# A change to a kernel

A Trainium2 kernel in Tile for eight cores. Each change is traced through the code before it is run; then its result is given, and at the end why.

## The inputs

From the reference program:

~~~python
D_MODEL = 2048
BATCH = 1
SEQ = 512
DEPTH = 2
GRID_W = 64
Q_BLOCK = 128
NORM_EPS = 1e-6
ROPE_THETA = 10000.0
NEG_INF = -1e30
A_HEADS = 8
A_DQK = 64
A_DV = 2 * A_DQK
A_WIDTH = A_HEADS * A_DV
B_HEADS = 8
B_NOPE = 128
B_ROPE = 64
B_DV = 128
B_Q_RANK = 768
B_KV_RANK = 512
B_WIDTH = B_HEADS * B_DV
C_HEADS = 8
C_DH = 128
C_WIDTH = C_HEADS * C_DH
NA_KH = 8
NA_KW = 16
D_HEADS = 8
D_KV_HEADS = 2
D_DH = 128
D_WIDTH = D_HEADS * D_DH
EVEN_SPLITS = (A_HEADS * 2 * A_DQK, A_HEADS * 2 * A_DQK, A_WIDTH, A_WIDTH,
               B_Q_RANK, B_KV_RANK, B_ROPE, B_WIDTH)
ODD_SPLITS = (C_WIDTH, C_WIDTH, C_WIDTH, C_WIDTH,
              D_HEADS * D_DH, D_KV_HEADS * D_DH, D_KV_HEADS * D_DH, D_WIDTH)
EVEN_IN = sum(EVEN_SPLITS)
ODD_IN = sum(ODD_SPLITS)
N_EVEN = (DEPTH + 1) // 2
N_ODD = DEPTH // 2
kernel_name = "hybrid_diffattn_mla_natten_axialgqa_encoder"
_drawn_inputs = setup_float32
def setup_float32(seed: int = 0) -> dict:
    key = jax.random.key(0)
    ks = jax.random.split(key, 20)
    def nrm(k, shape, scale):
        return jax.random.normal(k, shape, jnp.float32) * scale
    def gain(k, shape):
        return 1.0 + 0.02 * jax.random.normal(k, shape, jnp.float32)
    return {
        "x": nrm(ks[0], (BATCH, SEQ, D_MODEL), 1.0),
        "pre_norm": gain(ks[1], (DEPTH, D_MODEL)),
        "post_norm": gain(ks[2], (DEPTH, D_MODEL)),
        "even_w_in": nrm(ks[3], (N_EVEN, D_MODEL, EVEN_IN), D_MODEL ** -0.5),
        "even_w_out": nrm(ks[4], (N_EVEN, A_WIDTH + B_WIDTH, D_MODEL), (A_WIDTH + B_WIDTH) ** -0.5),
        "diff_lambda_q1": nrm(ks[5], (N_EVEN, A_DQK), 0.1),
        "diff_lambda_k1": nrm(ks[6], (N_EVEN, A_DQK), 0.1),
        "diff_lambda_q2": nrm(ks[7], (N_EVEN, A_DQK), 0.1),
        "diff_lambda_k2": nrm(ks[8], (N_EVEN, A_DQK), 0.1),
        "diff_subln": gain(ks[9], (N_EVEN, A_DV)),
        "mla_q_norm": gain(ks[10], (N_EVEN, B_Q_RANK)),
        "mla_w_uq": nrm(ks[11], (N_EVEN, B_Q_RANK, B_HEADS * (B_NOPE + B_ROPE)), B_Q_RANK ** -0.5),
        "mla_kv_norm": gain(ks[12], (N_EVEN, B_KV_RANK)),
        "mla_w_ukv": nrm(ks[13], (N_EVEN, B_KV_RANK, B_HEADS * (B_NOPE + B_DV)), B_KV_RANK ** -0.5),
        "odd_w_in": nrm(ks[14], (N_ODD, D_MODEL, ODD_IN), D_MODEL ** -0.5),
        "odd_w_out": nrm(ks[15], (N_ODD, C_WIDTH + D_WIDTH, D_MODEL), (C_WIDTH + D_WIDTH) ** -0.5),
        "na_rpb": nrm(ks[16], (N_ODD, C_HEADS, 2 * NA_KH - 1, 2 * NA_KW - 1), 0.1),
        "gqa_q_norm": gain(ks[17], (N_ODD, D_DH)),
        "gqa_k_norm": gain(ks[18], (N_ODD, D_DH)),
    }
def setup_float32(seed=0):
    import zlib
    import numpy as np
    out = dict(_drawn_inputs(seed))
    spreads = {}
    factors = {'diff_lambda_q1': 64.0,
     'mla_q_norm': 8.0,
     'mla_kv_norm': 8.0,
     'gqa_q_norm': 8.0,
     'gqa_k_norm': 8.0,
     'diff_lambda_k2': 3.291,
     'diff_subln': 5.172,
     'na_rpb': 6.976}
    for name, (base, spread) in spreads.items():
        noise = np.random.default_rng([zlib.crc32(name.encode()), seed]).standard_normal(out[name].shape)
        drawn = base * np.exp(spread * noise) if base else spread * noise
        out[name] = __import__('jax').numpy.asarray(drawn.astype(out[name].dtype))
    for name, factor in factors.items():
        out[name] = (out[name] * factor).astype(out[name].dtype)
    return out
def setup_inputs():
    return {k: jnp.asarray(v).astype(jnp.bfloat16) for k, v in setup_float32(0).items()}
~~~

## The kernel

This version passes the check below. Parts that the changes do not touch are left out, as marked.

~~~python
import math
import numpy as np
from concourse import mybir, bass
F32 = mybir.dt.float32
F16 = mybir.dt.float16
BF = mybir.dt.bfloat16
ACTF = mybir.ActivationFunctionType
OP = mybir.AluOpType
AX = mybir.AxisListType
GROUPS = [list(range(8))]
NBANK = {"a": 4, "s": 2, "w": 1, "o": 1}
def input_shard_spec():
    c = ("core_a", "core_b", "hbm")
    return {
        "mla_w_uq": (None, None, c),
        "mla_w_ukv": (None, None, c),
        "na_rpb": (None, c, None, None),
    }
def _consts():
    p = np.arange(128)
    ident = np.eye(128, dtype=np.float32)
    selh = (p[:, None] % 64 == p[None, :] % 64).astype(np.float32)
    sel8 = np.zeros((128, 8), np.float32)
    for r in range(64):
        sel8[r, r % 8] = 1.0
    kc = np.arange(64)[None, :]
    cc = (p % 64)[:, None]
    c0 = np.clip(cc - 8, 0, 48)
    mask = np.where((kc >= c0) & (kc < c0 + 16), 3e38, -1e30).astype(np.float32)
    flip = np.zeros((128, 64), np.float32)
    flip[np.arange(64), 63 - np.arange(64)] = 1.0
    f32 = np.concatenate([ident, selh, sel8, mask, flip], 1)
    t = np.arange(512, dtype=np.float64)
    inv = 10000.0 ** (-np.arange(32, dtype=np.float64) / 32)
    ang = t[None, :] * inv[:, None]
    cos, sin = np.cos(ang), np.sin(ang)
    tq = np.concatenate([cos, cos, -sin, sin], 0) * 192.0 ** -0.5
    cosd = np.concatenate([cos] * 4, 0)
    sind = np.concatenate([sin] * 4, 0)
    al = -np.abs(p[:, None] + 384 - np.arange(896)[None, :]).astype(np.float64)
    dupi = np.zeros((128, 128))
    dupr = np.zeros((128, 128))
    for m in range(128):
        i = m % 64
        dupi[i, m] = 1.0
        if i < 32:
            dupr[i + 32, m] = -1.0
        else:
            dupr[i - 32, m] = 1.0
    row, col = t // 64, t % 64
    ar, ac = row[:, None] * inv[None, :], col[:, None] * inv[None, :]
    dcos = np.concatenate([np.cos(ar), np.cos(ar), np.cos(ac), np.cos(ac)], 1)
    dsin = np.concatenate([-np.sin(ar), np.sin(ar), -np.sin(ac), np.sin(ac)], 1)
    dcos = dcos.reshape(4, 128, 128).transpose(1, 0, 2).reshape(128, 512)
    dsin = dsin.reshape(4, 128, 128).transpose(1, 0, 2).reshape(128, 512)
    f16 = np.concatenate([al, dupi, dupr, tq, cosd, sind, dcos, dsin], 1).astype(np.float16)
    return np.ascontiguousarray(f32), np.ascontiguousarray(f16)
def kernel(tc, ins, outs):
    nc = tc.nc
    V, S, P, T = nc.vector, nc.scalar, nc.gpsimd, nc.tensor
    ds = bass.ds
    pid = nc.partition_id()
    cf32, cf16 = _consts()
    cf32_d = nc.inline_tensor(cf32, name="cf32")
    cf16_d = nc.inline_tensor(cf16, name="cf16")
    slopes_d = nc.inline_tensor(
        np.repeat((2.0 ** (-np.arange(1, 9))).astype(np.float32)[:, None], 128, 1), name="slopes"
    )
    dq = cf16[:, 1152 + 1536:].reshape(128, 2, 4, 128)
    dq_d = nc.inline_tensor(np.ascontiguousarray(dq.transpose(2, 0, 1, 3)), name="dquart")
    NOSYNC = mybir.DependencyInfo(mybir.DependencyClass.NoSync, mybir.DependencyReason.DATA)
    SYNC = mybir.DependencyInfo(mybir.DependencyClass.Sync, mybir.DependencyReason.DATA)
    x = ins["x"]
    W0, W1 = ins["even_w_in"], ins["odd_w_in"]
    out = outs[0]
    EPS = 1e-6
    from contextlib import ExitStack
    es = ExitStack()
    with es:
        cp = es.enter_context(tc.sbuf_pool(name="cp", bufs=1))
        wp = es.enter_context(tc.sbuf_pool(name="wp", bufs=1))
        tp = es.enter_context(tc.sbuf_pool(name="tp", bufs=2))
        ps = es.enter_context(tc.psum_pool(name="ps", bufs=8))
        def bank(dt=F32, tag="w"):
            return ps.tile([128, 512 if dt == F32 else 1024], dt, name="bank" + tag, tag=tag, bufs=NBANK[tag])
        def after(ins_, other):
            tc.add_manual_dep(ins_.ins, other.ins.name, SYNC, reason="load pacing")
        xo = cp.tile([128, 1024], BF, name="xo", tag="xo")
        gpre1 = cp.tile([128, 1024], BF, name="gpre1", tag="gpre1")
        c32 = cp.tile([128, 392], F32, name="c32")
        for h in range(2):
            nc.sync.dma_start(out=xo[h * 64:(h + 1) * 64, :], in_=x[0, ds(pid * 64, 64), h * 1024:(h + 1) * 1024])
        S.dma_start(out=c32[:], in_=cf32_d[:, :])
        for h in range(2):
            S.dma_start(out=gpre1[h * 64:(h + 1) * 64, :],
                        in_=ins["pre_norm"][0:1, h * 1024:(h + 1) * 1024].broadcast_to([64, 1024]))
        def wcol(W, off, n):
            return W[0, :, ds(off, n)].rearrange("(k p) c -> p k c", p=128)
        pad = cp.tile([16, 127], BF, name="pad")
        V.memset(pad[:], 0.0)
        tt = cp.tile([64, 17, 64], BF, name="tt")
        P.memset(tt[:], 0.0)
        wcv = wp.tile([128, 16, 168], BF, name="wcv")
        wva = wp.tile([128, 16, 128], BF, name="wva")
        wqk = wp.tile([128, 16, 256], BF, name="wqk", tag="wqk")
        wg = wp.tile([128, 16, 256], BF, name="wg", tag="wg")
        nc.sync.dma_start(out=wcv[:, :, 0:96], in_=wcol(W0, pid * 96 + 4096, 96))
        nc.sync.dma_start(out=wcv[:, :, 96:160], in_=wcol(W0, pid * 64 + 4864, 64))
        nc.sync.dma_start(out=wcv[:, :, 160:168], in_=wcol(W0, pid * 8 + 5376, 8))
        paced = []
        def load(t_, src):
            paced.append(nc.sync.dma_start(out=t_, in_=src))
            return paced[-1]
        smalls = []
        def small_load(t_, src):
            smalls.append(nc.sync.dma_start(out=t_, in_=src))
        ld_k = load(wqk[:, :, 128:256], wcol(W0, pid * 128 + 1024, 128))
        nc.sync.dma_start(out=pad[0:15, 48:79], in_=ins["na_rpb"][0, 0, :, :])
        gcv = cp.tile([128, 160], BF, name="gcv")
        nc.sync.dma_start(out=gcv[:, 0:96], in_=ins["mla_q_norm"][0:1, ds(pid * 96, 96)].broadcast_to([128, 96]))
        nc.sync.dma_start(out=gcv[:, 96:160], in_=ins["mla_kv_norm"][0:1, ds(pid * 64, 64)].broadcast_to([128, 64]))
        slope = cp.tile([128, 1], F32, name="slope")
        nc.sync.dma_start(out=slope[:], in_=slopes_d[ds(pid, 1), :].rearrange("o p -> p o"))
        lam4 = cp.tile([128, 4, 64], BF, name="lam4")
        for i, nme in enumerate(("diff_lambda_q1", "diff_lambda_k1", "diff_lambda_q2", "diff_lambda_k2")):
            nc.sync.dma_start(out=lam4[:, i, :], in_=ins[nme][0:1, :].broadcast_to([128, 64]))
        subln = cp.tile([128, 128], BF, name="subln")
        nc.sync.dma_start(out=subln[:], in_=ins["diff_subln"][0:1, :].broadcast_to([128, 128]))
        c16 = cp.tile([128, cf16.shape[1]], F16, name="c16")
        nc.sync.dma_start(out=c16[:, 0:896], in_=cf16_d[:, 0:896])
        ld_q = load(wqk[:, :, 0:128], wcol(W0, pid * 128, 128))
        ld_v = load(wva[:], wcol(W0, pid * 128 + 2048, 128))
        ld_ga = load(wg[:, :, 0:128], wcol(W0, pid * 128 + 3072, 128))
        pad_d = nc.dram_tensor("rpb_pad", [16, 127], BF)
        ld_pad = nc.sync.dma_start(out=pad_d[:, :], in_=pad[:])
        ld_c = load(c16[:, 896:2688], cf16_d[:, 896:2688])
        wukv = wp.tile([128, 4, 256], BF, name="wukv")
        load(wukv[:], ins["mla_w_ukv"][0, :, :].rearrange("(p k) c -> p k c", k=4))
        wuq = wp.tile([128, 6, 256], BF, name="wuq")
# ... lines 140 to 144 left out
        small_load(tt[:, 1:16, :], bass.AP(a0.tensor, a0.offset, [[1, 64], [127, 15], [1, 64]]))
        ld_gb = load(wg[:, :, 128:256], wcol(W0, pid * 128 + 5440, 128))
        def wout(name, W, tag):
            w_ = wp.tile([128, 16, 256], BF, name=name, tag=tag)
            v_ = W[0, :, ds(pid * 256, 256)].rearrange("(k p) c -> p k c", p=128)
            for h in range(2):
                load(w_[:, h * 8:(h + 1) * 8, :], v_[:, h * 8:(h + 1) * 8, :])
            return w_
        wo1 = wout("wo1", ins["even_w_out"], "wo1")
        xr = cp.tile([128, 4, 256], BF, name="xr")
        small_load(xr[:], x[0, :, ds(pid * 256, 256)].rearrange("(t p) c -> p t c", p=128))
        gpost1 = cp.tile([128, 256], BF, name="gpost1")
        small_load(gpost1[:], ins["post_norm"][0:1, ds(pid * 256, 256)].broadcast_to([128, 256]))
        gpost2 = cp.tile([128, 256], BF, name="gpost2")
        small_load(gpost2[:], ins["post_norm"][1:2, ds(pid * 256, 256)].broadcast_to([128, 256]))
        g2row = cp.tile([2, 128], BF, name="g2row")
        small_load(g2row[:], ins["pre_norm"][1, ds(pid * 256, 256)].rearrange("(k p) -> k p", p=128))
        grp, qtr = pid // 4, pid % 4
        gkn = cp.tile([128, 2, 128], BF, name="gkn")
        small_load(gkn[:, 0, :], ins["gqa_q_norm"][0:1, :].broadcast_to([128, 128]))
        small_load(gkn[:, 1, :], ins["gqa_k_norm"][0:1, :].broadcast_to([128, 128]))
        dqt = cp.tile([128, 2, 128], F16, name="dqt")
        small_load(c16[:, 2688:3712], cf16_d[:, 2688:3712])
        small_load(dqt[:], dq_d[ds(qtr, 1), :, :, :].rearrange("o p a b -> p (o a) b"))
        w2v = wp.tile([128, 16, 256], BF, name="w2v")
        w2k = wp.tile([128, 16, 256], BF, name="w2k")
        w2c = wp.tile([128, 16, 256], BF, name="w2c")
        w2g = wp.tile([128, 16, 256], BF, name="w2g", tag="wg")
        load(w2v[:, :, 0:128], wcol(W1, pid * 128 + 2048, 128))
        load(w2v[:, :, 128:256], wcol(W1, pid * 128 + 4096, 128))
        load(w2k[:, :, 0:128], wcol(W1, grp * 128 + 5120, 128))
        n_mid = len(paced)
        load(w2k[:, :, 128:256], wcol(W1, grp * 128 + 5376, 128))
        n_early = len(paced)
# ... lines 179 to 182 left out
        wo2 = wout("wo2", ins["odd_w_out"], "wqk")
# ... lines 184 to 186 left out
        warm = cp.tile([1, 2], F32, name="warm")
# ... lines 188 to 193 left out
        def seg(n):
            a = o_[0]
            o_[0] += n
            return c16[:, a:a + n]
        alb, dupi, dupr, tq, cosd, sind, dcos, dsin = [seg(n) for n in (896, 128, 128, 512, 512, 512, 512, 512)]
        identh = cp.tile([128, 128], F16, name="identh")
        V.tensor_copy(identh[:], identf)
        mhalf = cp.tile([128, 8], F32, name="mhalf")
        P.memset(mhalf[:], -0.5)
        def powh(out_, in_, cols):
            P.tensor_tensor(out=out_, in0=in_, in1=mhalf[:, 0:cols], op=OP.pow)
        def rstd(out_, sum_, n, cols, eps=EPS):
            ms = tp.tile([128, 8], F32, name="ms", tag="ms")
            i_ = V.tensor_scalar(ms[:, 0:cols], sum_, 1.0 / n, eps, OP.mult, OP.add)
            powh(out_, ms[:, 0:cols], cols)
            return i_
        def gather(dst, src, pat, sem, **kw):
            return sem[0].remote_dma_broadcast_einops(dst, src, remote_sem=sem[1], repeat=pat, **kw)
        def gather1(pairs):
            with tc.collective(replica_groups=GROUPS, shared_outs=[p_[0] for p_ in pairs], sems=1) as cc:
                inc = 0
                for d_, s_, pat, kw in pairs:
                    inc += cc.remote_dma_broadcast_einops(d_, s_, remote_sem=cc.sems[0], repeat=pat, **kw)
                cc.wait_inc(cc.sems[0], inc, acquire=[p_[0] for p_ in pairs])
        def gather2(a, b):
            with tc.collective(replica_groups=GROUPS, shared_outs=[a[0][:], b[0][:]], sems=2) as cc:
                incs = [cc.remote_dma_broadcast_einops(d_[:], s_[:], remote_sem=cc.sems[n], repeat="R p t -> S p R t")
                        for n, (d_, s_) in enumerate((a, b))]
                for n, (d_, s_) in enumerate((a, b)):
                    cc.wait_inc(cc.sems[n], incs[n], acquire=[d_[:]])
        ssx = cp.tile([128, 2], F32, name="ssx")
        junk = tp.tile([128, 512], F16, name="junk", tag="junk")
        S.activation(junk[:], xo[:, 0:512], ACTF.Square, accum_out=ssx[:, 0:1])
        junkv = tp.tile([128, 512], F16, name="junkv", tag="junkv", bufs=1)
        V.tensor_tensor_reduce(out=junkv[:], in0=xo[:, 512:1024], in1=xo[:, 512:1024], scale=1.0, scalar=0.0,
                               op0=OP.mult, op1=OP.add, accum_out=ssx[:, 1:2])
# ... lines 230 to 232 left out
        r0 = cp.tile([128, 1], F32, name="r0")
        rstd(r0[:], pr_[:, 0:1], 2048, 1)
        h16 = cp.tile([128, 1024], F16, name="h16", tag="h16")
        hs = cp.tile([128, 4, 64, 4], F16, name="hs", tag="hs")
        HT = wp.tile([128, 4, 8, 64, 4], F16, name="HT", tag="HT")
# ... lines 238 to 245 left out
        with tc.collective(replica_groups=GROUPS, shared_outs=[HT[:]], sems=4) as cc:
# ... lines 247 to 250 left out
            for i in range(4):
                cc.wait_inc(cc.sems[i], incs[i], acquire=[HT[:, i, :, :, :]])
        def wkt(i, c):
            return (c % 2) * 8 + 2 * i + c // 2
# ... lines 255 to 269 left out
        lj = tp.tile([128, 64], F32, name="lj")
        lsum = cp.tile([128, 2], F32, name="lsum")
# ... lines 272 to 274 left out
        lexp = cp.tile([128, 2], F32, name="lexp")
        S.activation(lexp[:], lsum[:], ACTF.Exp)
        lam_init = 0.8 - 0.6 * math.exp(0.0)
        nlam = cp.tile([128, 1], F32, name="nlam")
        V.tensor_sub(nlam[:], lexp[:, 1:2], lexp[:, 0:1])
        V.tensor_scalar_add(nlam[:], nlam[:], -lam_init)
        irho = cp.tile([128, 1], F32, name="irho")
        V.tensor_scalar(irho[:], nlam[:], -1.0, None, OP.mult)
        V.tensor_tensor(out=irho[:], in0=irho[:], in1=nlam[:], op=OP.max)
        V.tensor_scalar_max(irho[:], irho[:], 1.0)
        V.reciprocal(irho[:], irho[:])
        lrs = cp.tile([128, 2], F32, name="lrs")
        V.tensor_copy(lrs[:, 0:1], irho[:])
        V.tensor_tensor(out=lrs[:, 1:2], in0=nlam[:], in1=irho[:], op=OP.mult)
        epsr = cp.tile([128, 1], F32, name="epsr")
        V.tensor_scalar(epsr[:], irho[:], irho[:], EPS, OP.mult, OP.mult)
        alt = cp.tile([128, 896], F16, name="alt")
        V.tensor_scalar(alt[:], alb, slope[:, 0:1], None, OP.mult)
        sublg = cp.tile([128, 128], F32, name="sublg")
        V.tensor_scalar_mul(sublg[:], subln[:], 0.5 * (1.0 - lam_init))
        const_es.close()
        def proj_T(w, n0, at={}):
            pp = bank(tag="a")
            for n in range(16):
                if n in at:
                    at[n]()
                i, c = n // 4, n % 4
                T.matmul(pp[:], w[:, wkt(i, c), n0:n0 + 128], HT[:, i, :, :, c], start=(n == 0), stop=(n == 15))
            return pp
        def proj_tok(w, n0, ts=range(4), pp=None):
            pp = pp or bank(tag="a")
            for t in ts:
                for i in range(4):
                    for c in range(4):
                        T.matmul(pp[:, t * 128:(t + 1) * 128], HT[:, i, 2 * t:2 * t + 2, :, c], w[:, wkt(i, c), n0:n0 + 128],
                                 start=(i + c == 0), stop=(i + c == 6))
            return pp
        def gate(pg, name, u=None):
            th = tp.tile([128, 512], F16, name="th" + name, tag="th")
            S.activation(th[:], pg[:], ACTF.Tanh, scale=0.5)
            if u is None:
                u = cp.tile([128, 512], F16, name="u" + name)
            V.scalar_tensor_tensor(out=u[:], in0=th[:], scalar=1.0, in1=pg[:], op0=OP.add, op1=OP.mult)
            return u
        ORDERED = {mybir.EngineType.PE, mybir.EngineType.Activation, mybir.EngineType.DVE}
        region = ExitStack()
        region.enter_context(tc.manual_schedule(engines=ORDERED))
        ssum = cp.tile([128, 8], F32, name="ssum")
        def latv(t, a, b):
            return latp[t // 2][:, (t % 2) * 168 + a:(t % 2) * 168 + b]
        for t in range(4):
            junk = tp.tile([128, 512], F16, name="junk", tag="junk")
            S.activation(junk[:, 0:96], latv(t, 0, 96), ACTF.Square, accum_out=ssum[:, t:t + 1])
            last_ss = S.activation(junk[:, 96:160], latv(t, 96, 160), ACTF.Square, accum_out=ssum[:, 4 + t:5 + t])
        cx = cp.tile([128, 4, 168], F16, name="cx")
        for t in range(4):
            S.activation(cx[:, t, 160:168], latv(t, 160, 168), ACTF.Copy)
        kT = cp.tile([128, 512], F16, name="kT")
        S.activation(kT[:], proj_T(wqk, 128)[:], ACTF.Copy)
        qT = cp.tile([128, 512], F16, name="qT")
        S.activation(qT[:], proj_T(wqk, 0)[:], ACTF.Copy, scale=0.125)
        sg1 = cp.tile([128, 8, 8], F32, name="sg1")
        gather1([(sg1[:], ssum[:], "R p c -> S p R c", {})])
        tot = cp.tile([128, 8], F32, name="tot")
# ... lines 339 to 341 left out
        rq = cp.tile([128, 8], F32, name="rq")
# ... lines 343 to 353 left out
        cqs = cp.tile([96, 512], F16, name="cqs")
        cks = cp.tile([72, 512], F16, name="cks")
# ... lines 356 to 360 left out
        cq = cp.tile([128, 6, 512], F16, name="cq", tag="cq")
        ckv = cp.tile([128, 4, 512], F16, name="ckv", tag="ckv")
        krg = cp.tile([64, 512], F16, name="krg")
# ... lines 364 to 366 left out
        vA = cp.tile([128, 4, 128], F16, name="vA")
        V.tensor_copy(vA[:].rearrange("p t c -> p (t c)"), proj_tok(wva, 0)[:])
        uAg = cp.tile([128, 4, 128], F16, name="uAg")
        ga = [None]
        def gate_a(n):
            ga[0] = proj_tok(wg, 0, (2 * n, 2 * n + 1), ga[0])
        def gate_a_out():
            uA = gate(ga[0], "A")
            V.tensor_tensor(out=uAg[:], in0=uA[:].rearrange("p (t c) -> p t c", t=4),
                            in1=sublg[:].unsqueeze(1).to_broadcast([128, 4, 128]), op=OP.mult)
        ogA = cp.tile([128, 512], F16, name="ogA")
        sA = [dict() for _ in range(4)]
        def a_scores(t):
            tsl = slice(t * 128, (t + 1) * 128)
            mx = tp.tile([128, 2], F32, name="mx", tag="mx", bufs=5)
            sm = tp.tile([128, 2], F32, name="sm", tag="sm", bufs=5)
            pr = []
            for m in range(2):
                pS = bank(tag="s")
                T.matmul(pS[:], qT[m * 64:(m + 1) * 64, tsl], kT[m * 64:(m + 1) * 64, :], start=True, stop=True)
                sb = tp.tile([128, 512], F32, name="sS", tag="sS%d" % m)
                V.tensor_tensor_reduce(out=sb[:], in0=pS[:], in1=alt[:, 384 - 128 * t:896 - 128 * t], scale=-1.0,
                                       scalar=3e38, op0=OP.add, op1=OP.min, accum_out=mx[:, m:m + 1])
                p_ = tp.tile([128, 512], F16, name="pA", tag="pA%d" % m, bufs=3)
# ... lines 391 to 393 left out
        def a_diag(t):
            rs = tp.tile([128, 2], F32, name="rs", tag="rs", bufs=3)
            V.reciprocal(rs[:], sA[t]["sm"][:])
            dg = tp.tile([128, 2, 128], F16, name="dgA", tag="dgA")
            for m in range(2):
                V.tensor_scalar(dg[:, m, :], identh[:], rs[:, m:m + 1], lrs[:, m:m + 1], OP.mult, OP.mult)
            sA[t].update(dg=dg)
        def a_weights(t):
            pr, dg = sA[t]["pr"], sA[t]["dg"]
            pW = bank()
            for kt in range(4):
                for m in range(2):
                    T.matmul(pW[:, kt * 128:(kt + 1) * 128], pr[m][:, kt * 128:(kt + 1) * 128], dg[:, m, :],
                             start=(m == 0), stop=(m == 1))
            wT = tp.tile([128, 512], F16, name="wT", tag="wT")
            S.activation(wT[:], pW[:], ACTF.Copy)
            sA[t].update(wT=wT)
        def a_values(t):
            wT = sA[t]["wT"]
            po = bank(tag="o")
            for kt in range(4):
                T.matmul(po[:, 0:128], wT[:, kt * 128:(kt + 1) * 128], vA[:, kt, :], start=(kt == 0), stop=(kt == 3))
            so = tp.tile([128, 1], F32, name="so", tag="so", bufs=4)
            osb = tp.tile([128, 128], F32, name="osb", tag="osb", bufs=4)
            junk = tp.tile([128, 512], F16, name="junk", tag="junk")
            S.activation(junk[:, 0:128], po[:, 0:128], ACTF.Square, accum_out=so[:])
            S.activation(osb[:], po[:, 0:128], ACTF.Copy)
            sA[t].update(so=so, osb=osb)
        def a_norm(t):
            ro = tp.tile([128, 1], F32, name="ro", tag="ro", bufs=4)
            rstd(ro[:], sA[t]["so"][:], 128, 1, eps=epsr[:, 0:1])
            sA[t].update(ro=ro)
        def a_gate(t):
            og = tp.tile([128, 128], F16, name="og", tag="og", bufs=3)
            V.scalar_tensor_tensor(out=og[:], in0=sA[t]["osb"][:], scalar=sA[t]["ro"][:], in1=uAg[:, t, :], op0=OP.mult, op1=OP.mult)
            sA[t].update(og=og)
        def a_out(t):
            pt = bank(F16)
            T.transpose(pt[:, 0:128], sA[t]["og"][:], identh[:])
            S.activation(ogA[:, t * 128:(t + 1) * 128], pt[:, 0:128], ACTF.Copy)
        OTA = wp.tile([128, 8, 512], F16, name="OTA", tag="OTA")
        last_og = [None]
        def attn_T(name, smm, v, uT, bias=None):
            og_ = cp.tile([128, 512], F16, name="og" + name)
            d_ = [dict() for _ in range(4)]
            po_ = [None]
            def scores(t):
                pS = bank(tag="s")
                smm(t, pS)
                d_[t].update(pS=pS)
            def probs(t):
                pS = d_[t]["pS"]
                mx = tp.tile([128, 2], F32, name="mx" + name, tag="mx", bufs=5)
                sm = tp.tile([128, 2], F32, name="sm" + name, tag="sm", bufs=5)
                p_ = tp.tile([128, 512], F16, name="p" + name, tag="pA%d" % (t % 2), bufs=3)
                if bias is not None:
                    sb = tp.tile([128, 512], F32, name="sS" + name, tag="sS%d" % (t % 2))
                    V.tensor_tensor_reduce(out=sb[:], in0=pS[:], in1=bias(t), scale=-1.0, scalar=3e38, op0=OP.add,
                                           op1=OP.min, accum_out=mx[:, 0:1])
                    S.activation(p_[:], sb[:], ACTF.Exp, bias=mx[:, 0:1], scale=-1.0, accum_out=sm[:, 0:1])
                else:
                    V.reduce_max(mx[:, 0:1], pS[:], AX.X, negate=True)
                    S.activation(p_[:], pS[:], ACTF.Exp, bias=mx[:, 0:1], accum_out=sm[:, 0:1])
                d_[t].update(p=p_, sm=sm)
            def diag(t):
                sm = d_[t]["sm"]
                V.reciprocal(sm[:, 1:2], sm[:, 0:1])
                dg = tp.tile([128, 128], F16, name="dg" + name, tag="dg" + name)
                V.tensor_scalar(dg[:], identh[:], sm[:, 1:2], 0.5, OP.mult, OP.mult)
                d_[t].update(dg=dg)
            def weights(t):
                p_, dg = d_[t]["p"], d_[t]["dg"]
                pT = bank()
                for kt in range(4):
                    T.matmul(pT[:, kt * 128:(kt + 1) * 128], p_[:, kt * 128:(kt + 1) * 128], dg[:], start=True, stop=True)
                wT = tp.tile([128, 512], F16, name="wT" + name, tag="wT")
                S.activation(wT[:], pT[:], ACTF.Copy)
                d_[t].update(wT=wT)
            def values(t):
                wT = d_[t]["wT"]
                if t % 2 == 0:
                    po_[0] = bank(tag="o")
                o0 = (t % 2) * 128
                for kt in range(4):
                    T.matmul(po_[0][:, o0:o0 + 128], v(kt), wT[:, kt * 128:(kt + 1) * 128], start=(kt == 0), stop=(kt == 3))
                if t % 2 == 1:
                    h2 = slice((t // 2) * 256, (t // 2) * 256 + 256)
                    last_og[0] = V.tensor_tensor(out=og_[:, h2], in0=po_[0][:, 0:256], in1=uT[:, h2], op=OP.mult)
            return og_, ((0, 0, scores), (1, 0, probs), (2, 0, diag), (2, 1, weights), (3, 1, values))
        def pipeline(tasks, fill, post):
            last = max(n + t_[0][-1][0] for n, t_ in enumerate(tasks) if t_)
            for step in range(last + 1):
                for late in (0, 1):
                    for k in range(8):
                        for n, t_ in enumerate(tasks):
                            if t_ and k < len(t_[0]) and t_[0][k][1] == late and n + t_[0][k][0] == step:
                                t_[0][k][2](t_[1])
                    if late == 0:
                        for f in fill.get(step, ()):
                            f()
                for f in post.get(step, ()):
                    f()
        a_stages = ((0, 0, a_scores), (2, 0, a_diag), (2, 1, a_weights), (3, 1, a_values), (4, 1, a_norm), (5, 1, a_gate),
                    (6, 1, a_out))
        kn = cp.tile([128, 512], F16, name="kn")
        vB = cp.tile([128, 4, 128], F16, name="vB")
        kr1 = cp.tile([128, 512], F32, name="kr1", tag="xo")
        kr2 = cp.tile([128, 512], F32, name="kr2", tag="gpre1")
        kpe = cp.tile([128, 512], F16, name="kpe")
        qn = cp.tile([128, 512], F16, name="qn")
        qp = cp.tile([128, 512], F16, name="qp")
        uB = cp.tile([128, 512], F16, name="uB")
        mb = {}
        def mla_kv():
            pkn = mb["kn"] = bank(tag="a")
            for k in range(4):
                T.matmul(pkn[:], wukv[:, k, 0:128], ckv[:, k, :], start=(k == 0), stop=(k == 3))
            pv = mb["v"] = bank(tag="a")
            for t in range(4):
                for k in range(4):
                    T.matmul(pv[:, t * 128:(t + 1) * 128], ckv[:, k, t * 128:(t + 1) * 128], wukv[:, k, 128:256],
                             start=(k == 0), stop=(k == 3))
        def mla_kv_out():
            V.tensor_copy(kn[:], mb["kn"][:])
            S.activation(vB[:].rearrange("p t c -> p (t c)"), mb["v"][:], ACTF.Copy)
        def mla_rope_k():
            for nme, w_ in (("r1", dupi), ("r2", dupr)):
                mb[nme] = bank(tag="a")
                T.matmul(mb[nme][:], w_[0:64, :], krg[:], start=True, stop=True)
        def mla_rope_out():
            V.tensor_tensor(out=kr1[:], in0=mb["r1"][:], in1=cosd, op=OP.mult)
            V.tensor_tensor(out=kr2[:], in0=mb["r2"][:], in1=sind, op=OP.mult)
            P.tensor_tensor(out=kpe[:], in0=kr1[:], in1=kr2[:], op=OP.add)
        def mla_q(n):
            pq_ = mb["q%d" % n] = bank(tag="a")
            for k in range(6):
                T.matmul(pq_[:], wuq[:, k, n * 128:(n + 1) * 128], cq[:, k, :], start=(k == 0), stop=(k == 5))
        def mla_qn_out():
            S.activation(qn[:], mb["q0"][:], ACTF.Copy, scale=192.0 ** -0.5)
        def mla_qp_out():
            V.tensor_tensor(out=qp[:], in0=mb["q1"][:], in1=tq, op=OP.mult)
        gb = [None]
        def gate_b(n):
            if n == 0:
                gb[0] = bank(tag="a")
            for k in range(8 * n, 8 * n + 8):
                i, c = k // 4, k % 4
                T.matmul(gb[0][:], wg[:, wkt(i, c), 128:256], HT[:, i, :, :, c], start=(k == 0), stop=(k == 15))
        def smm_b(t, pS):
            T.matmul(pS[:], qn[:, t * 128:(t + 1) * 128], kn[:], start=True, stop=False)
            T.matmul(pS[:], qp[:, t * 128:(t + 1) * 128], kpe[:], start=False, stop=True)
        def out_half(pm, O_, wo, w0, ts, first):
            for t in ts:
                if len(pm) <= t:
                    pm.append(bank(tag="a"))
                for r in range(8):
                    m_ = T.matmul(pm[t][:, 0:256], O_[:, r, t * 128:(t + 1) * 128], wo[:, w0 + r, :],
                                  start=(first and r == 0), stop=(not first and r == 7))
            return m_
        ogB, b_stages = attn_T("B", smm_b, lambda kt: vB[:, kt, :], uB)
        pm = []
        OTB = wp.tile([128, 8, 512], F16, name="OTB", tag="OTB")
        L = lambda f, *a: (lambda: f(*a))
        pipeline([(a_stages, t) for t in range(4)] + [None] + [(b_stages, t) for t in range(4)],
                 {0: [L(gate_a, 0)], 1: [L(gate_a, 1)], 2: [mla_kv], 3: [mla_rope_k, L(mla_q, 0)], 4: [L(mla_q, 1)],
                  5: [L(gate_b, 0)], 6: [L(gate_b, 1)]},
                 {1: [gate_a_out], 2: [mla_kv_out], 3: [mla_rope_out, mla_qn_out], 4: [mla_qp_out],
                  6: [lambda: gate(gb[0], "B", uB)]})
        gather2((OTA, ogA), (OTB, ogB))
        ah = out_half(pm, OTA, wo1, 0, range(4), True)
        region.close()
        after(paced[n_mid], last_og[0])
        st1 = cp.tile([128, 16], F32, name="st1")
        for t in range(4):
            junkv = tp.tile([128, 512], F16, name="junkv", tag="junkv", bufs=1)
            xx = V.tensor_tensor_reduce(out=junkv[:, 0:256], in0=xr[:, t, :], in1=xr[:, t, :], scale=1.0, scalar=0.0,
                                        op0=OP.mult, op1=OP.add, accum_out=st1[:, 12 + t:13 + t])
            tc.add_manual_dep(xx.ins, last_og[0].ins.name, NOSYNC, reason="behind the attention")
        g2p = cp.tile([128, 2], F32, name="g2p")
        identb = cp.tile([2, 2], BF, name="identb")
        V.tensor_copy(identb[:], c32[0:2, 0:2])
        gp = bank(BF)
        gt_ = T.transpose(gp[:, 0:2], g2row[:, :], identb[:])
        tc.add_manual_dep(gt_.ins, ah.ins.name, NOSYNC, reason="behind the attention")
        V.tensor_copy(g2p[:], gp[:, 0:2])
        bh = out_half(pm, OTB, wo1, 8, range(4), False)
        mg = cp.tile([128, 4, 256], F32, name="mg", tag="mg")
        def sq(src, acc):
            junk = tp.tile([128, 512], F16, name="junk", tag="junk")
            S.activation(junk[:, 0:256], src, ACTF.Square, accum_out=acc)
        for t in range(4):
            V.tensor_tensor(out=mg[:, t, :], in0=pm[t][:, 0:256], in1=gpost1[:], op=OP.mult)
            sq(pm[t][:, 0:256], st1[:, t:t + 1])
            sq(mg[:, t, :], st1[:, 4 + t:5 + t])
            junkv = tp.tile([128, 256], F32, name="junkf", tag="junkf")
            V.tensor_tensor_reduce(out=junkv[:, 0:256], in0=mg[:, t, :], in1=xr[:, t, :], scale=1.0, scalar=0.0,
                                   op0=OP.mult, op1=OP.add, accum_out=st1[:, 8 + t:9 + t])
        flipb = cp.tile([64, 64], BF, name="flipb")
        V.tensor_copy(flipb[:], c32[0:64, 328:392])
        ttm = cp.tile([128, 16, 64], BF, name="ttm")
        for h in range(2):
            pt_ = bank()
            for par in range(2):
                fl = T.matmul(pt_[par * 64:(par + 1) * 64, :], flipb[:],
                              tt[:, 1 - par + 8 * h:9 - par + 8 * h, :], start=True, stop=True)
                tc.add_manual_dep(fl.ins, bh.ins.name, NOSYNC, reason="while the statistics are exchanged")
            V.tensor_tensor(out=ttm[:, 8 * h:8 * h + 8, :], in0=pt_[:].rearrange("p (a b) -> p a b", a=8),
                            in1=maskc.unsqueeze(1).to_broadcast([128, 8, 64]), op=OP.min)
        sg2 = cp.tile([128, 8, 16], F32, name="sg2")
        gather1([(sg2[:], st1[:], "R p c -> S p R c", {})])
        tt2 = cp.tile([128, 16], F32, name="tt2")
        V.tensor_reduce(out=tt2[:], in_=sg2[:].rearrange("p r c -> p c r"), axis=AX.X, op=OP.add)
        rm = cp.tile([128, 4], F32, name="rm")
        rstd(rm[:], tt2[:, 0:4], 2048, 4)
        q1 = cp.tile([128, 4], F32, name="q1")
        V.tensor_tensor(out=q1[:], in0=tt2[:, 4:8], in1=rm[:], op=OP.mult)
        V.scalar_tensor_tensor(out=q1[:], in0=tt2[:, 8:12], scalar=2.0, in1=q1[:], op0=OP.mult, op1=OP.add)
        V.tensor_tensor(out=q1[:], in0=q1[:], in1=rm[:], op=OP.mult)
        V.tensor_tensor(out=q1[:], in0=q1[:], in1=tt2[:, 12:16], op=OP.add)
        r2 = cp.tile([128, 4], F32, name="r2")
        ms2_ = rstd(r2[:], q1[:], 2048, 4)
        x1 = cp.tile([128, 4, 256], F32, name="x1")
        h2_ = cp.tile([128, 4, 256], F16, name="h2_", tag="h16")
        hs2 = cp.tile([128, 4, 2, 128], F16, name="hs2", tag="hs")
        HT2 = wp.tile([128, 4, 8, 2, 128], F16, name="HT2", tag="HT")
        for t in range(4):
            xi = V.scalar_tensor_tensor(out=x1[:, t, :], in0=mg[:, t, :], scalar=rm[:, t:t + 1], in1=xr[:, t, :], op0=OP.mult, op1=OP.add)
            tc.add_manual_dep(xi.ins, ms2_.ins.name, NOSYNC, reason="the norm chain first")
        for t in range(4):
            S.activation(h2_[:, t, :], x1[:, t, :], ACTF.Copy, scale=r2[:, t:t + 1])
            hp = bank(F16, tag="swso"[t])
            for k in range(2):
                T.transpose(hp[:, k * 128:(k + 1) * 128], h2_[:, t, k * 128:(k + 1) * 128], identh[:])
            V.tensor_tensor(out=hs2[:, t, :, :], in0=hp[:, 0:256].rearrange("p (k t) -> p k t", k=2),
                            in1=g2p[:].unsqueeze(2).to_broadcast([128, 2, 128]), op=OP.mult)
        with tc.collective(replica_groups=GROUPS, shared_outs=[HT2[:]], sems=4) as cc:
            incs = []
            for t in range(4):
                incs.append(cc.remote_dma_broadcast_einops(
                    HT2[:, t, :, :, :], hs2[:, t, :, :], remote_sem=cc.sems[t], repeat="R p k t -> S p R k t"))
            for t in range(4):
                cc.wait_inc(cc.sems[t], incs[t], acquire=[HT2[:, t, :, :, :]])
        KS = [(k // 2, k % 2, k) for k in range(16)]
        pvq = [bank(tag="a") for _ in range(2)]
        first2 = None
        def vq_tile(t):
            for r, kk, k in KS:
                mm_ = T.matmul(pvq[t // 2][:, (t % 2) * 256:(t % 2) * 256 + 256], HT2[:, t, r, kk, :], w2v[:, k, :],
                               start=(k == 0), stop=(k == 15))
            return mm_
        region = ExitStack()
        region.enter_context(tc.manual_schedule(engines=ORDERED))
# ... lines 646 to 648 left out
        hq = cp.tile([128, 16, 128], F16, name="hq", tag="cq")
        V.tensor_copy(hq[:], HT2[:, ds(qtr, 1), :, :, :].rearrange("p o r k t -> p (o r k) t"))
        pkv = bank(tag="a")
        for r, kk, k in KS:
            T.matmul(pkv[:, 0:256], hq[:, k, :], w2k[:, k, :], start=(k == 0), stop=(k == 15))
        vq_tile(3)
        def swap32(ap):
            return ap.rearrange("p (g b c) -> p g b c", b=2, c=32)
        def rope_tok(dst, src, cosT, sinT, n, name):
            rt = tp.tile([128, 512], F16, name="rt" + name, tag="rt", bufs=1)
            sv, sn, rv = swap32(src), swap32(sinT), swap32(rt[:, 0:n])
            V.tensor_tensor(out=rv[:, :, 0, :], in0=sv[:, :, 1, :], in1=sn[:, :, 0, :], op=OP.mult)
            V.tensor_tensor(out=rv[:, :, 1, :], in0=sv[:, :, 0, :], in1=sn[:, :, 1, :], op=OP.mult)
            r3 = tp.tile([128, 512], F16, name="r3" + name, tag="r3", bufs=1)
            V.tensor_tensor(out=r3[:, 0:n], in0=src, in1=cosT, op=OP.mult)
            V.tensor_tensor(out=dst, in0=r3[:, 0:n], in1=rt[:, 0:n], op=OP.add)
        kvs = cp.tile([128, 256], F16, name="kvs")
        ssk = tp.tile([128, 1], F32, name="ssk")
        junk = tp.tile([128, 512], F16, name="junk", tag="junk")
        S.activation(junk[:, 0:128], pkv[:, 0:128], ACTF.Square, accum_out=ssk[:])
        rk = cp.tile([128, 1], F32, name="rk")
        rstd(rk[:], ssk[:], 128, 1)
        kg = tp.tile([128, 512], F16, name="kg", tag="kg", bufs=1)
        V.scalar_tensor_tensor(out=kg[:, 0:128], in0=pkv[:, 0:128], scalar=rk[:], in1=gkn[:, 1, :], op0=OP.mult, op1=OP.mult)
        kro = tp.tile([128, 512], F16, name="kro", tag="kro")
        rope_tok(kro[:, 0:128], kg[:, 0:128], dqt[:, 0, :], dqt[:, 1, :], 128, "k")
        S.activation(kvs[:, 128:256], pkv[:, 128:256], ACTF.Copy)
        kvg = cp.tile([128, 8, 256], F16, name="kvg", tag="ckv")
        kvd = cp.tile([128, 4, 256], F16, name="kvd")
        def kv_send():
            pkT = bank(F16)
            T.transpose(pkT[:, 0:128], kro[:, 0:128], identh[:])
            S.activation(kvs[:, 0:128], pkT[:, 0:128], ACTF.Copy)
            gather1([(kvg[:], kvs[:], "R p c -> S p R c", {})])
        vC = cp.tile([128, 4, 128], F16, name="vC")
        ssq = cp.tile([128, 4], F32, name="ssq")
        rqd = cp.tile([128, 4], F32, name="rqd")
        qg = tp.tile([128, 512], F16, name="qg", tag="kg", bufs=1)
        for b in range(2):
            bv = pvq[b][:].rearrange("p (t c) -> p t c", t=2)
            S.activation(vC[:, 2 * b:2 * b + 2, :], bv[:, :, 0:128], ACTF.Copy)
            for t in (2 * b, 2 * b + 1):
                junk = tp.tile([128, 512], F16, name="junk", tag="junk")
                S.activation(junk[:, 0:128], bv[:, t % 2, 128:256], ACTF.Square, accum_out=ssq[:, t:t + 1])
        mq = tp.tile([128, 8], F32, name="mq", tag="ms")
        V.tensor_scalar(mq[:, 0:4], ssq[:], 1.0, 128.0 * EPS, OP.mult, OP.add)
        powh(rqd[:], mq[:, 0:4], 4)
        for t in range(4):
            V.scalar_tensor_tensor(out=qg[:, t * 128:(t + 1) * 128], in0=pvq[t // 2][:, (t % 2) * 256 + 128:(t % 2) * 256 + 256],
                                   scalar=rqd[:, t:t + 1], in1=gkn[:, 0, :], op0=OP.mult, op1=OP.mult)
        qro = tp.tile([128, 512], F16, name="qro", tag="kro")
        rope_tok(qro[:], qg[:], dcos, dsin, 512, "q")
        def proj2_T(w, n0, at={}):
            pp = bank(tag="a")
            for r, kk, k in KS:
                if k in at:
                    at[k]()
                T.matmul(pp[:], w[:, k, n0:n0 + 128], HT2[:, :, r, kk, :], start=(k == 0), stop=(k == 15))
            return pp
        kc = cp.tile([128, 512], F16, name="kc")
        S.activation(kc[:], proj2_T(w2c, 0, {8: kv_send})[:], ACTF.Copy)
        qd = cp.tile([128, 512], F16, name="qd")
        def qd_out():
            qdp = bank(F16)
            for t in range(4):
                T.transpose(qdp[:, t * 128:(t + 1) * 128], qro[:, t * 128:(t + 1) * 128], identh[:])
            V.tensor_copy(qd[:], qdp[:, 0:512])
        qc = cp.tile([128, 512], F16, name="qc")
        S.activation(qc[:], proj2_T(w2c, 128, {10: qd_out})[:], ACTF.Copy, scale=128.0 ** -0.5)
        V.tensor_copy(kvd[:], kvg[:, ds(grp * 4, 4), :])
        uD = cp.tile([128, 512], F16, name="uD")
        uC = cp.tile([128, 512], F16, name="uC")
        g2 = {}
        def gate2(name, n0, u, n):
            if n == 0:
                g2[name] = bank(tag="a")
            for r, kk, k in KS[8 * n:8 * n + 8]:
                T.matmul(g2[name][:], w2g[:, k, n0:n0 + 128], HT2[:, :, r, kk, :], start=(k == 0), stop=(k == 15))
        def smm_d(t, pS):
            T.matmul(pS[:], qd[:, t * 128:(t + 1) * 128], kvd[:, :, 0:128], start=True, stop=True)
        ogD, d_stages = attn_T("D", smm_d, lambda kt: kvd[:, kt, 128:256], uD)
        OTD = wp.tile([128, 8, 512], F16, name="OTD", tag="OTA")
        def smm_c(t, pS):
            T.matmul(pS[:], qc[:, t * 128:(t + 1) * 128], kc[:], start=True, stop=True)
        ogC, c_stages = attn_T("C", smm_c, lambda kt: vC[:, kt, :], uC,
                     bias=lambda t: ttm[:, 7 - 2 * t:15 - 2 * t, :].rearrange("p a b -> p (a b)"))
        OTC = wp.tile([128, 8, 512], F16, name="OTC", tag="OTB")
        pm = []
        pipeline([(d_stages, t) for t in range(4)] + [(c_stages, t) for t in range(4)],
                 {0: [L(gate2, "D", 128, uD, 0)], 1: [L(gate2, "D", 128, uD, 1)], 2: [L(gate2, "C", 0, uC, 0)],
                  3: [L(gate2, "C", 0, uC, 1)]},
                 {1: [lambda: gate(g2["D"], "D", uD)], 3: [lambda: gate(g2["C"], "C", uC)]})
        gather2((OTD, ogD), (OTC, ogC))
        out_half(pm, OTD, wo2, 8, range(4), True)
        region.close()
        out_half(pm, OTC, wo2, 0, range(4), False)
        mg2 = cp.tile([128, 4, 256], F32, name="mg2", tag="mg")
        st2 = cp.tile([128, 4], F32, name="st2")
        for t in range(4):
            sq(pm[t][:, 0:256], st2[:, t:t + 1])
            V.tensor_tensor(out=mg2[:, t, :], in0=pm[t][:, 0:256], in1=gpost2[:], op=OP.mult)
        sg3 = cp.tile([128, 8, 4], F32, name="sg3")
        gather1([(sg3[:], st2[:], "R p c -> S p R c", {})])
        tt3 = cp.tile([128, 4], F32, name="tt3")
        V.tensor_reduce(out=tt3[:], in_=sg3[:].rearrange("p r c -> p c r"), axis=AX.X, op=OP.add)
        rm2 = cp.tile([128, 4], F32, name="rm2")
        rstd(rm2[:], tt3[:], 2048, 4)
        y = cp.tile([128, 4, 256], BF, name="y")
        Y = wp.tile([128, 4, 8, 256], BF, name="Y", tag="HT")
        for t in range(4):
            V.scalar_tensor_tensor(out=y[:, t, :], in0=mg2[:, t, :], scalar=rm2[:, t:t + 1], in1=x1[:, t, :], op0=OP.mult, op1=OP.add)
        with tc.collective(replica_groups=GROUPS, shared_outs=[Y[:]], sems=4) as cc:
            incs = []
            for t in range(4):
                incs.append(cc.remote_dma_broadcast_einops(Y[:, t, :, :], y[:, t, :], remote_sem=cc.sems[t],
                                                           repeat="R p c -> S p R c"))
            for t in range(4):
                cc.wait_inc(cc.sems[t], incs[t], acquire=[Y[:, t, :, :]])
        for t in range(4):
            nc.sync.dma_start(out=out[0, t * 128:(t + 1) * 128, :], in_=Y[:, t, :, :].rearrange("p r c -> p (r c)"))
~~~

## The check

Each version is built for the chip and then run in the instruction-level simulator with its race detector on. The run must end, and the outputs must be finite and agree with the reference within bounds. A version can fail by a data race, a semaphore race, a deadlock, NaN or inf, wrong values, a read of memory that it has not written, or a refusal by the build. The simulator fills memory that was never written with NaN and refuses most reads of bytes that still belong to an earlier tile. Tile gives a tile its slot at its first write; tiles of one tag take their slots in the order in which the code first writes them, while other ready work may be reordered; a deadlock over slots is found when the kernel is built.

## Change 1, to the kernel above

~~~diff
--- before.py
+++ after.py
@@ -1,6 +1,7 @@
 import math
 import numpy as np
 from concourse import mybir, bass
+from concourse.libnrt import PhysicalAddress, get_dma_mask_from_physical, logical_to_physical_core_id
 F32 = mybir.dt.float32
 F16 = mybir.dt.float16
 BF = mybir.dt.bfloat16
@@ -550,6 +551,14 @@
                     m_ = T.matmul(pm[t][:, 0:256], O_[:, r, t * 128:(t + 1) * 128], wo[:, w0 + r, :],
                                   start=(first and r == 0), stop=(not first and r == 7))
             return m_
+        def out_part(pm, get, wo, w0, ts, first):
+            for t in ts:
+                if len(pm) <= t:
+                    pm.append(bank(tag="a"))
+                for r in range(8):
+                    m_ = T.matmul(pm[t][:, 0:256], get(r, t), wo[:, w0 + r, :],
+                                  start=(first and r == 0), stop=(not first and r == 7))
+            return m_
         ogB, b_stages = attn_T("B", smm_b, lambda kt: vB[:, kt, :], uB)
         pm = []
         OTB = wp.tile([128, 8, 512], F16, name="OTB", tag="OTB")
@@ -732,37 +741,56 @@
             T.matmul(pS[:], qc[:, t * 128:(t + 1) * 128], kc[:], start=True, stop=True)
         ogC, c_stages = attn_T("C", smm_c, lambda kt: vC[:, kt, :], uC,
                      bias=lambda t: ttm[:, 7 - 2 * t:15 - 2 * t, :].rearrange("p a b -> p (a b)"))
-        OTC = wp.tile([128, 8, 512], F16, name="OTC", tag="OTB")
+        OTC = wp.tile([128, 2, 8, 256], F16, name="OTC", tag="OTB")
         pm = []
         pipeline([(d_stages, t) for t in range(4)] + [(c_stages, t) for t in range(4)],
                  {0: [L(gate2, "D", 128, uD, 0)], 1: [L(gate2, "D", 128, uD, 1)], 2: [L(gate2, "C", 0, uC, 0)],
                   3: [L(gate2, "C", 0, uC, 1)]},
                  {1: [lambda: gate(g2["D"], "D", uD)], 3: [lambda: gate(g2["C"], "C", uC)]})
-        gather2((OTD, ogD), (OTC, ogC))
-        out_half(pm, OTD, wo2, 8, range(4), True)
+        with tc.collective(replica_groups=GROUPS, shared_outs=[OTD[:], OTC[:]], sems=3) as cc:
+            parts = [(OTD[:], ogD[:])] + [(OTC[:, h], ogC[:, h * 256:(h + 1) * 256]) for h in range(2)]
+            incs = [cc.remote_dma_broadcast_einops(d_, s_, remote_sem=cc.sems[n], repeat="R p t -> S p R t")
+                    for n, (d_, s_) in enumerate(parts)]
+            for n, (d_, s_) in enumerate(parts):
+                cc.wait_inc(cc.sems[n], incs[n], acquire=[d_])
+        get_d = lambda r, t: OTD[:, r, t * 128:(t + 1) * 128]
+        get_c = lambda r, t: OTC[:, t // 2, r, (t % 2) * 128:(t % 2) * 128 + 128]
+        for ts in ((0, 1), (2, 3)):
+            out_part(pm, get_d, wo2, 8, ts, True)
+            out_part(pm, get_c, wo2, 0, ts, False)
         region.close()
-        out_half(pm, OTC, wo2, 0, range(4), False)
         mg2 = cp.tile([128, 4, 256], F32, name="mg2", tag="mg")
-        st2 = cp.tile([128, 4], F32, name="st2")
-        for t in range(4):
-            sq(pm[t][:, 0:256], st2[:, t:t + 1])
+        Y = wp.tile([128, 4, 8, 256], BF, name="Y", tag="HT")
+        st2 = [cp.tile([128, 2], F32, name=f"st2{h}") for h in range(2)]
+        sg3 = [cp.tile([128, 8, 2], F32, name=f"sg3{h}") for h in range(2)]
+        tt3 = [cp.tile([128, 2], F32, name=f"tt3{h}") for h in range(2)]
+        rm2 = [cp.tile([128, 2], F32, name=f"rm2{h}") for h in range(2)]
+        y = [cp.tile([128, 256], BF, name=f"y{t}") for t in range(4)]
+        for t in range(4):
+            sq(pm[t][:, 0:256], st2[t // 2][:, t % 2:t % 2 + 1])
             V.tensor_tensor(out=mg2[:, t, :], in0=pm[t][:, 0:256], in1=gpost2[:], op=OP.mult)
-        sg3 = cp.tile([128, 8, 4], F32, name="sg3")
-        gather1([(sg3[:], st2[:], "R p c -> S p R c", {})])
-        tt3 = cp.tile([128, 4], F32, name="tt3")
-        V.tensor_reduce(out=tt3[:], in_=sg3[:].rearrange("p r c -> p c r"), axis=AX.X, op=OP.add)
-        rm2 = cp.tile([128, 4], F32, name="rm2")
-        rstd(rm2[:], tt3[:], 2048, 4)
-        y = cp.tile([128, 4, 256], BF, name="y")
-        Y = wp.tile([128, 4, 8, 256], BF, name="Y", tag="HT")
-        for t in range(4):
-            V.scalar_tensor_tensor(out=y[:, t, :], in0=mg2[:, t, :], scalar=rm2[:, t:t + 1], in1=x1[:, t, :], op0=OP.mult, op1=OP.add)
-        with tc.collective(replica_groups=GROUPS, shared_outs=[Y[:]], sems=4) as cc:
-            incs = []
+        with tc.collective(replica_groups=GROUPS, shared_outs=[g_[:] for g_ in sg3], sems=2) as cc:
+            incs = [cc.remote_dma_broadcast_einops(sg3[h][:], st2[h][:], remote_sem=cc.sems[h], repeat="R p c -> S p R c")
+                    for h in range(2)]
+            for h in range(2):
+                cc.wait_inc(cc.sems[h], incs[h], acquire=[sg3[h][:]])
+        for h in range(2):
+            V.tensor_reduce(out=tt3[h][:], in_=sg3[h][:].rearrange("p r c -> p c r"), axis=AX.X, op=OP.add)
+            rstd(rm2[h][:], tt3[h][:], 2048, 2)
+            for t in (2 * h, 2 * h + 1):
+                V.scalar_tensor_tensor(out=y[t][:], in0=mg2[:, t, :], scalar=rm2[h][:, t % 2:t % 2 + 1], in1=x1[:, t, :],
+                                       op0=OP.mult, op1=OP.add)
+        with tc.collective(replica_groups=GROUPS, shared_outs=[Y[:]], sems=4, stream="rows") as cc:
             for t in range(4):
-                incs.append(cc.remote_dma_broadcast_einops(Y[:, t, :, :], y[:, t, :], remote_sem=cc.sems[t],
-                                                           repeat="R p c -> S p R c"))
-            for t in range(4):
-                cc.wait_inc(cc.sems[t], incs[t], acquire=[Y[:, t, :, :]])
+                for arm in tc.SwitchCoreId([mybir.EngineType.Pool]):
+                    rank = arm.logical % 8
+                    phys = [logical_to_physical_core_id(arm.logical % 128 - rank + r, arm.node_id_4, trn_type="TRN2")
+                            for r in range(8)]
+                    masks = [get_dma_mask_from_physical(p_, phys[0]) for p_ in phys]
+                    pa = PhysicalAddress.from_phys(phys[0])
+                    cc.remote_dma(Y[:, t, rank, :], y[t][:], remote_sem=cc.sems[t], pid=pa.pnc, routing_id=pa.rid,
+                                  dma_engine_mask=masks[rank])
+                    if rank == 0:
+                        cc.wait_inc(cc.sems[t], sum(m.bit_count() for m in masks), acquire=[Y[:, t, :, :]])
         for t in range(4):
             nc.sync.dma_start(out=out[0, t * 128:(t + 1) * 128, :], in_=Y[:, t, :, :].rearrange("p r c -> p (r c)"))
~~~

### Trace

1. The diff, hunk by hunk.
 - An import adds `PhysicalAddress`, `get_dma_mask_from_physical` and `logical_to_physical_core_id`.
 - `out_part` is `out_half` with an accessor `get(r, t)` for the stationary operand. It uses `pm` and PSUM tag "a".
 - `OTC` becomes [128, 2, 8, 256], still under tag "OTB".
 - `gather2` for D and C becomes one collective with three semaphores: OTD whole, then OTC by halves.
 - The output matmuls run by tile pairs, and `region.close()` moves below the C products.
 - `st2`, `sg3`, `tt3`, `rm2` and `y` are split into separate tiles. The statistics exchange gets two semaphores.
 - The gather of `Y` becomes `cc.remote_dma` inside `tc.SwitchCoreId`, on stream "rows", with `pid=pa.pnc` taken from `phys[0]`.
 - The final stores from `Y` to `out` are unchanged.

2. Does the new OTC layout agree between sender and reader? The old row is 8·512·2 = 8192 bytes and the new one is 2·8·256·2 = 8192, so the slot fits. The send for h=0 puts `ogC[:, 0:256]` into `OTC[:, 0]` at rank index R, and h=1 puts columns 256 to 511 into `OTC[:, 1]`. The reader `OTC[:, t // 2, r, (t % 2) * 128:(t % 2) * 128 + 128]` gives, for t=0, half 0, columns 0:128; for t=1, half 0, 128:256; for t=3, half 1, 128:256. That is token t·128 each time. The accessor line itself settles the question in favour of the change.

3. Are both halves of ogC written before they are sent? In `values`, t=1 writes `h2` = 0:256 and t=3 writes 256:512. Each send names its own half as source, so Tile sees the dependency. Semaphores 0, 1 and 2 are one per part, and each `wait_inc` acquires the part it counts. No increment of one part can meet another part's wait.

4. Does the accumulation survive the new order? First trip, ts=(0,1): D appends pm[0] and pm[1], with start at r=0 and no stop. C then finds `len(pm)` = 2, reuses both, and stops at r=7. Second trip, ts=(2,3): pm[2] and pm[3] are appended, D starts and C stops. The Trainium skill states that a starting matmul clears the written bits of the whole bank on its quadrants. Each pm[t] is its own [128, 512] F32 bank, so no open group is cleared by another's start. Weight rows are 8 + r for D and r for C, as in the replaced calls.

5. Can the longer manual region block? Tag "a" has four banks. The pipeline's earlier tenants are the two gate2 accumulators; `gate` reads them at post steps 1 and 3, before any `out_part` line. Earlier tenants pvq, pkv and the projections were evacuated before the pipeline. pm needs four banks and holds all four until `mg2` and `sq` read them, with no fifth request afterwards. In the region PE waits on OTD and OTC, whose sends need ogD and ogC; DVE produced both earlier in the order. No cycle forms.

6. Do the split tiles share slots by accident? Pool `cp` has one buffer per tag. `attn_T` already creates `og_` with `name="og" + name` and no tag, and ogD and ogC are live together in one slot pool, so a name yields its own slot. st20, st21, sg30, sg31, tt30, tt31, rm20, rm21 and y0 to y3 are distinct names. Data bytes match the old total: y is 4·512 = 2048 as before, and sg3 is 2·64 = 128. Only padding grows, so a space sum is not called for.

7. Are the statistics complete before they are sent? t=0 and 1 write st2[0] columns 0 and 1; t=2 and 3 write st2[1]. Each sends [128, 2] into [128, 8, 2] with its own semaphore. The reduction over r gives tt3[h], `rstd` writes two columns, and `rm2[h][:, t % 2:t % 2 + 1]` selects t=2 as rm2[1] column 0 and t=3 as column 1. Both pow calls stay on GpSimd with SBUF operands, which is legal there. The arithmetic equals the old one.

8. Who writes Y now? Previously each send broadcast y to all ranks: "R p c -> S p R c". Now, on a core of rank 3 at t=0, the only send is `cc.remote_dma(Y[:, t, rank, :], y[t][:], ...)` with `pa = PhysicalAddress.from_phys(phys[0])`. phys[0] is built with r=0, so the target is the group's rank 0 core. Rank 0 sends to itself; ranks 1 to 7 also send to rank 0. Over t=0, 1, 2 and 3 the target never changes. Core 0's Y is filled: eight ranks × 256 columns = 2048 per row. No printed line writes Y on ranks 1 to 7.

9. Does core 0's count add up? Rank r's send uses `masks[r]`, and the wait on `cc.sems[t]` is the sum of bit counts over the eight masks. Each t has its own semaphore, so tile 1's arrivals cannot satisfy tile 0's wait. If a send adds one per engine in its mask, the count is right; the increment rule of this call is not in printed code. Core 0 waits for t=0 before sending t=1, while the others send without waiting on it, so no cycle arises.

10. Who reads Y on ranks 1 to 7? The closing loop, `nc.sync.dma_start(out=out[0, t * 128:(t + 1) * 128, :], in_=Y[:, t, :, :]...)`, is outside the switch and has no rank test, so all eight cores run it. Could a wait have covered them? `cc.wait_inc` sits under `if rank == 0`, so those ranks take no acquire; the broadcast's wait on every rank went with the removed block.

11. What do those bytes hold? Y uses tag "HT", pool `wp`, one buffer, so its slot is that of HT2: 4·8·2·128·2 = 16384 bytes against Y's 4·8·256·2 = 16384. On cores 1 to 7 all of Y's range still carries HT2's normalised activations in float16. The store of t=0 reads bytes that belong to an earlier tile, and the simulator refuses such a read. Were it let through, those cores' outputs would hold unrelated values.

12. Could those stores be harmless because only core 0's output is compared? That would excuse the values, but the reads still execute on seven cores. Whether the checker treats a remote-target tile as written on all ranks, since `shared_outs=[Y[:]]` names it everywhere, is not shown. That leaves some room for a pass.

13. Weighing. The OTC halves, PSUM groups and split statistics hold up. The one fault follows from the target `phys[0]` together with the unconditional store: seven cores read a Y no one wrote, on every schedule. It should be met first as a refused read of stale tile bytes, ahead of any comparison of values. The forecast is that failure, tempered by the possibility that only rank 0's output and memory count.

Verdict before the run: it reads memory that it has not written, or goes out of bounds (chance of passing: 36 in 100).

### Result

The version read memory that it had not written, or went out of bounds.

~~~text
concourse.bass_interp.WorkerFailure: Worker process crashed during simulation: 2 (exit code 1), 3 (exit code 1), 4 (exit code 1), 5 (exit code 1), 6 (exit code 1), 7 (exit code 1), 8 (exit code 1)
Worker 2 raised RuntimeError: Attempt to read data for sbuf tensor Y_1620 (id: 280) accessed memory that's potentially conflicting with
- HT2_1093 (line 627, id: 199)
(The other workers' errors are in this exception's `raised`, and on stderr.)
~~~

## Trying a fix

Steps 8, 10 and 11 found it: workers 2 to 8 match the seven ranks whose Y nobody writes, and HT2 is the earlier tag "HT" tenant. Sending only to phys[0] is the fault; each rank's store needs all rows and its own wait, so the broadcast returns.

~~~diff
--- before.py
+++ after.py
@@ -783,14 +783,7 @@
         with tc.collective(replica_groups=GROUPS, shared_outs=[Y[:]], sems=4, stream="rows") as cc:
             for t in range(4):
-                for arm in tc.SwitchCoreId([mybir.EngineType.Pool]):
-                    rank = arm.logical % 8
-                    phys = [logical_to_physical_core_id(arm.logical % 128 - rank + r, arm.node_id_4, trn_type="TRN2")
-                            for r in range(8)]
-                    masks = [get_dma_mask_from_physical(p_, phys[0]) for p_ in phys]
-                    pa = PhysicalAddress.from_phys(phys[0])
-                    cc.remote_dma(Y[:, t, rank, :], y[t][:], remote_sem=cc.sems[t], pid=pa.pnc, routing_id=pa.rid,
-                                  dma_engine_mask=masks[rank])
-                    if rank == 0:
-                        cc.wait_inc(cc.sems[t], sum(m.bit_count() for m in masks), acquire=[Y[:, t, :, :]])
+                inc = cc.remote_dma_broadcast_einops(Y[:, t, :, :], y[t][:], remote_sem=cc.sems[t],
+                                                     repeat="R p c -> S p R c")
+                cc.wait_inc(cc.sems[t], inc, acquire=[Y[:, t, :, :]])
         for t in range(4):
             nc.sync.dma_start(out=out[0, t * 128:(t + 1) * 128, :], in_=Y[:, t, :, :].rearrange("p r c -> p (r c)"))
~~~

Every rank now receives all eight slices of each Y[:, t] and acquires that range before the unconditional store reads it. The call returns its own count, and each t keeps one semaphore. Tile shapes, tags and space totals are unchanged. The remaining risks are the broadcast on stream "rows" and a fault in the split exchanges that the crash hid; both look small, since the halves and statistics traced clean. Chance of passing: 88 in 100.

The patched version passed the check.

The run confirms that with the broadcast back each core's stores read a filled `Y`; the patched version was not run on a chip. The patch cures the fault. It gives up the change's delivery of `Y` to core 0 alone, with its `cc.remote_dma` sends. The OTC halves, split statistics, separate `y` tiles and stream "rows" stay and passed together, though no run tested any of them alone. The closing store loop is another printed place: run on rank 0 alone, it would make no read of an unwritten `Y` on the other cores; whether the check takes only core 0's output is not shown.

## Why change 1 failed

The rule is the check's, and the failing run confirms it for these stores: most reads of bytes that still belong to an earlier tile are refused. Before the change, the broadcast with `repeat="R p c -> S p R c"` filled `Y` on every rank, so the closing loop needed no rank test.

On a chip (not run) the failing code would store stale `HT2` data from seven cores; whether that overwrites core 0's result depends on whether `out` is shared, which is not printed.

The trace in hindsight. Steps 8, 10 and 11 decided it, with the true cause. Step 9 is false in "Core 0 waits for t=0 before sending t=1": `cc.wait_inc` only declares a count, executes nothing here and delays no later send; later accesses to the acquired `Y` slice wait. Step 10 is false in "those ranks take no acquire": a read after the join waits on those ranks as well, for the largest count over the arms, and the join pads their count, so the wait passes with no data delivered. The conclusion stands.

The failing run settles part of step 12's doubt: naming `Y` in `shared_outs` does not count as writing it on every rank. Whether only core 0's output is compared stays open, since the patched version stores complete rows on all eight cores. Step 9's count per engine mask was left conditional; the failing run does not settle it, and the patched version no longer uses it. No verdict rested on left-out lines.

To carry over. When a broadcast is replaced by sends to one core, check that every later read of the destination is restricted to that core, or that something else writes those bytes on the cores that read them, since a declared wait on the other cores brings them no data.
